# A change to a kernel

A Trainium2 kernel in Tile. Each change is traced through the code before it is run; then its result is given, and at the end why.

## The inputs

From the reference program:

~~~python
D_MODEL = 1024
BATCH = 1
SEQ = 2048
DEPTH = 1
D_MIX = D_MODEL
D_GLA = D_MIX // 2
D_MLA = D_MIX - D_GLA
GLA_HEADS = 4
GLA_DV = D_GLA // GLA_HEADS
GLA_DK = GLA_DV // 2
GLA_QK = GLA_HEADS * GLA_DK
GLA_GATE_RANK = 16
GLA_TAU = 16.0
GLA_CHUNK = 64
MLA_HEADS = 4
MLA_DV = D_MLA // MLA_HEADS
MLA_D_NOPE = 128
MLA_D_ROPE = 64
MLA_Q_RANK = 256
MLA_KV_RANK = 128
ROPE_THETA = 10000.0
Q_BLOCK = 128
RMS_EPS = 1e-6
LN_EPS = 1e-5
DEEPNORM_ALPHA = (2.0 * DEPTH) ** 0.25
DEEPNORM_BETA = (8.0 * DEPTH) ** -0.25
IN_SPLITS = (GLA_QK, GLA_QK, D_GLA, D_GLA, GLA_GATE_RANK, GLA_GATE_RANK,
             MLA_Q_RANK, MLA_KV_RANK, MLA_D_ROPE, D_MLA)
IN_COLS = sum(IN_SPLITS)
kernel_name = "hymba_gla_mla_deepnorm_encoder"
~~~

The reference program's inputs, by name, type and shape:

~~~text
x: float32 [1, 2048, 1024]
positions: int32 [1, 2048]
w_in: float32 [1, 1024, 2528]
gla_wg2_fwd: float32 [1, 16, 256]
gla_bg_fwd: float32 [1, 256]
gla_wg2_bwd: float32 [1, 16, 256]
gla_bg_bwd: float32 [1, 256]
gla_norm_g: float32 [1, 128]
mla_q_norm_g: float32 [1, 256]
mla_w_uq: float32 [1, 256, 768]
mla_kv_norm_g: float32 [1, 128]
mla_w_ukv: float32 [1, 128, 1024]
w_out: float32 [1, 1024, 1024]
ln_g: float32 [1, 1024]
ln_b: float32 [1, 1024]
~~~

## The kernel

This version passes the check below. Parts that the changes do not touch are left out, as marked.

~~~python
import math
from contextlib import ExitStack, contextmanager
import numpy as np
import concourse.bass as bass
import concourse.tile as tile
from concourse import mybir
F32 = mybir.dt.float32
F32R = mybir.dt.float32r
I32 = mybir.dt.int32
AF = mybir.ActivationFunctionType
ALU = mybir.AluOpType
AX = mybir.AxisListType
PSUM = bass.MemoryType.PSUM
DRAM = bass.MemoryType.DRAM
P = 128
# ... lines 16 to 23 left out
QB = 512
NQB = S // QB
# ... lines 26 to 40 left out
PLACE = dict(
# ... lines 42 to 53 left out
    tot=11.2,
    tsum=12.04,
    rcp=13.55,
    keep=14.21,
    oh=12.34,
    ol=12.99,
    y=16.55,
    yc=16.9,
# ... lines 62 to 304 left out
class K:
    def __init__(self, tc, ins, out):
        self.tc, self.nc, self.ins, self.out = tc, tc.nc, ins, out
    def hi(self, dst, src, eng="act"):
        nc = self.nc
        if eng == "act":
            return nc.scalar.activation(dst, src, AF.Copy).ins
# ... lines 312 to 322 left out
    def in_order(self, last, engines=None):
# ... lines 324 to 326 left out
        n = next(k for k in reversed(range(len(traced))) if traced[k] is end) + 1
# ... lines 328 to 338 left out
    def rsqrt_a(self, pool, u, n, name, ps=None):
        nc = self.nc
        l, t, r = (pool.tile([P, n], F32, tag=f"rs_{i}{n}", name=f"{name}_{i}") for i in "ltr")
        if ps is None:
# ... lines 343 to 379 left out
    def load_x(self, c, name, n=1, parts=1):
        xs = []
        for j in range(n):
            xf = self.xfp.tile([P, NK, P], F32, tag="xf", name=f"{name}f{n * c + j}", bufs=2)
            for k in range(0, NK, NK // parts):
                ks = slice(k, k + NK // parts)
# ... lines 386 to 388 left out
    def split_x(self, pool, xs, c, name, eng="pool", parts=1):
# ... lines 390 to 392 left out
        for j, xf in enumerate(xs):
            for k in range(0, NK, NK // parts):
                ks = slice(k, k + NK // parts)
# ... lines 396 to 398 left out
    def run(self):
        tc, nc, ins = self.tc, self.nc, self.ins
        with ExitStack() as top:
            cp = top.enter_context(tc.tile_pool(name="const", bufs=1))
            self.cp = cp
            dp = top.enter_context(tc.tile_pool(name="scr", bufs=1, space=DRAM))
# ... lines 405 to 408 left out
            self.qa_s = [[dp.tile([P, H, QB], F32, name=f"q{p}_s{b}") for p in "hl"] for b in range(NQB)]
            self.qr_s = [[dp.tile([H, 64, QB], F32, name=f"r{p}_s{b}") for p in "hl"] for b in range(NQB)]
            self.gm_s = [dp.tile([P, H, QB], F32, name=f"gm_s{b}") for b in range(NQB)]
            self.oa_s = [dp.tile([P, H, P], F32, name=f"oa_s{c}") for c in range(NCH)]
            self.rope_s = [dp.tile([P, NCH, n, 32], F32, name=f"rope_s{n}") for n in (1, 2)]
            self.r_s = [dp.tile([1, H, QB], F32, name=f"r_s{b}") for b in range(NQB)]
            self.ob_s = [dp.tile([P, H, QB], F32, name=f"ob_s{b}") for b in range(NQB)]
            ident = cp.tile([P, P], F32, name="ident")
            self.ident = ident
# ... lines 418 to 432 left out
            self.wz = top.enter_context(tc.tile_pool(name="wz", bufs=2 * NK + 1, reuse_waits="tile"))
# ... lines 434 to 450 left out
    def rope_angles(self, pos_i, pos_f, invf, hpi):
        V = self.nc.vector
# ... lines 453 to 464 left out
        m1, rest = _trunc(big, 11)
        m2, rest = _trunc(rest, 11)
        m3, m4 = _trunc(rest, 11)
# ... lines 468 to 473 left out
        p1, rest = _trunc(twopi, 15)
        p2, p3 = _trunc(rest, 15)
# ... lines 476 to 493 left out
    def rope_tables(self, hpi):
        tc, nc, V = self.tc, self.nc, self.nc.vector
        keep = tc.keep_in_program_order
        keep(nc.scalar.activation(self.sin[:, :, 1, :], self.sin[:, :, 1, :], AF.Sin))
        keep(nc.scalar.activation(self.cos, self.cos, AF.Sin, scale=-1.0, bias=hpi))
        keep(nc.scalar.preload_act_table_set(EXP_LN))
# ... lines 500 to 502 left out
    def sweep_a(self):
        tc, nc, ins, cp = self.tc, self.nc, self.ins, self.cp
        with ExitStack() as ctx:
# ... lines 506 to 527 left out
            with tc.tile_pool(name="sta", bufs=1, reuse_waits="tile") as sta:
# ... lines 529 to 533 left out
                for g, (c0, n) in enumerate(A_GROUPS):
# ... lines 535 to 544 left out
                    if g == 0:
                        nc.sync.dma_start(self.ident, ins["ident"])
# ... lines 547 to 560 left out
            for i in range(NCH + 1):
# ... lines 562 to 580 left out
                if prev is not None:
                    steps = {(0, 4): ["qk"], (1, 3): ["kt"], (1, 7): ["intra"], (2, 3): ["state"], (2, 7): ["av"]}
                own = {(1, 2): ["lrT"], (1, 5): ["z"]} if i else {(1, 7): ["lrT"], (2, 1): ["z"]}
                for g, (c0, n) in enumerate(A_GROUPS):
# ... lines 585 to 588 left out
                    for k in range(NK):
                        self.mm3(pt[:, :n], xh[:, k, 0], xl[:, k, 0], W[k][0][:, c0:c0 + n],
                                 W[k][1][:, c0:c0 + n], start=(k == 0), stop=(k == NK - 1))
                        for nm in steps.get((g, k), ()):
                            getattr(self, "ga_" + nm)(prev)
                        for nm in own.get((g, k), ()):
# ... lines 595 to 628 left out
    def gate(self, c, xh, xl, pool, wide=False):
# ... lines 630 to 636 left out
        late = pool is self.wl
        u = self.silu(pool, pg, [P, 512], "ub" if late else "gs", f"{c}")
        (self.nc.gpsimd if late else self.store(c)).dma_start(self.u_s[c], u)
    def store(self, c):
        return self.nc.gpsimd if c in STORE_POOL else self.nc.sync
    def t512(self, d, name, dt=F32, bufs=1):
        return d["g1"].tile([P, H, P], dt, tag=name, name=f"{name}_{d['c']}", bufs=bufs)
    def ga_lrT(self, d):
        nc, c = self.nc, d["c"]
        tp = d["tr"].tile([P, 512], F32, tag="tr", name=f"lrT{c}")
        nc.tensor.transpose(tp[:98, :P], d["lr"].bitcast(F32), self.ident)
        d["lrT"] = d["g1"].tile([98, P], F32R, tag="lrT", name=f"lrTs{c}")
        self.hi(d["lrT"], tp[:98, :P])
    def ga_z(self, d):
        nc, c = self.nc, d["c"]
        V, Ac = nc.vector, nc.scalar
# ... lines 653 to 658 left out
        Ac.activation(za, z3, AF.Abs)
        Ac.activation(za, za, AF.Exp, scale=-1.0)
        Ac.activation(za, za, AF.Ln, bias=1.0)
# ... lines 662 to 675 left out
        Ac.activation(E2, b, AF.Exp, scale=-TAU_INV)
        Ac.activation(b, b, AF.Exp, scale=TAU_INV)
        Ac.activation(self.cw[:, c], cl, AF.Exp, scale=TAU_INV)
        d.update(E1=b, E2=E2)
    def ga_qk(self, d):
        nc, c = self.nc, d["c"]
        V = nc.vector
# ... lines 683 to 685 left out
        for h in range(H):
            nc.tensor.transpose(qT[:, h], d["q2"][:, h].rearrange("p a d -> p (a d)"), self.ident)
        kT = d["tr"].tile([P, H, P], F32, tag="tr", name=f"kT{c}")
        for h in range(H):
            nc.tensor.transpose(kT[:, h], d["k2"][:, h].rearrange("p a d -> p (a d)"), self.ident)
# ... lines 691 to 694 left out
        self.store(c).dma_start(self.qd_s[c], f2(qd))
        for r, j in ((slice(0, 64), 0), (slice(64, 128), 1)):
# ... lines 697 to 703 left out
    def ga_kt(self, d):
        nc, c = self.nc, d["c"]
        kt = d["tr"].tile([P, H, P], F32, tag="tr", name=f"kt{c}")
        for h in range(H):
            nc.tensor.transpose(kt[:, h], d["kd"][:, h], self.ident)
# ... lines 709 to 713 left out
    def ga_intra(self, d):
# ... lines 715 to 719 left out
        nc.scalar.activation(At, Ap[:, :, 1], AF.Copy)
# ... lines 721 to 726 left out
    def ga_av(self, d):
# ... lines 728 to 735 left out
        nc.scalar.activation(oi, Op[:, :, 1], AF.Copy)
        nc.vector.tensor_tensor(oi, Op[:, :, 0], oi, ALU.add)
        self.store(c).dma_start(self.oi_s[c], oi.rearrange("p h t -> p (h t)"))
    def ga_state(self, d):
# ... lines 740 to 748 left out
        nc.scalar.activation(Us, Up[:, :, 1], AF.Copy)
        V.tensor_tensor(Us, Up[:, :, 0], Us, ALU.add)
        lo, up = slice(0, 64), slice(64, 128)
        col = lambda j, r: cw[r, j, :, None].to_broadcast([64, H, P])
        G.tensor_tensor(Us, Us, cw[:, 1, :, None].to_broadcast([P, H, P]), ALU.mult)
        self.store(c).dma_start(self.su_s[c][lo], f2(Us)[lo])
        Sm = self.t512(d, "Sm")
        G.tensor_tensor(Sm[up], Sb[up], col(0, up), ALU.mult)
        self.store(c).dma_start(self.su_s[c][up], f2(Sm)[up])
# ... lines 758 to 786 left out
    def sweep_c(self):
        with ExitStack() as ctx:
# ... lines 789 to 798 left out
            def put(n, st, fn, *a, j=None):
                last = st == len(steps) - 1
                p = PLACE_C[n]
                p = (last and PLACE_C_LAST.get(n)) or (not st and PLACE_C_FIRST.get(n)) or p
                todo.append((st + (p if j is None else p[j]), len(todo), fn, a))
# ... lines 804 to 832 left out
    def su_wS(self):
        nc, gq, wqr = self.nc, self.gq, self.wqr
        nc.scalar.activation(gq, gq, AF.Copy, scale=QK_SCALE)
        for ct in range(2):
            nc.scalar.activation(wqr[:, ct], wqr[:, ct], AF.Copy, scale=gq[:, ct:ct + 1])
# ... lines 838 to 879 left out
    def of_step(self, s):
        return s["st"] // 2, slice((s["st"] % 2) * 256, (s["st"] % 2) * 256 + 256)
# ... lines 882 to 919 left out
    def c_sqm(self, d):
        sq = self.w1.tile([P, 256], F32, tag="sqm", name=f"sqm{d['c']}")
        ss = d["ssm"] = self.sm.tile([P, 2], F32, tag="ssm", name=f"ssm{d['c']}")
        Ac = self.nc.scalar
        Ac.activation(sq, d["pm"][:, 0:256], AF.Square, accum_out=ss[:, 0:1])
        Ac.activation(sq[:, 0:P], d["pm"][:, 256:384], AF.Square, accum_out=ss[:, 1:2])
# ... lines 926 to 933 left out
    def c_cq(self, d):
        d["cq"] = self.w1.tile([P, 256], F32, tag="cq", name=f"cq{d['c']}")
        self.nc.scalar.activation(d["cq"], d["pm"][:, 0:256], AF.Copy, scale=d["rm"][:, 0:1])
    def c_ckv(self, d):
        d["ckv"] = self.w1.tile([P, P], F32, tag="ckv", name=f"ckv{d['c']}")
        self.nc.scalar.activation(d["ckv"], d["pm"][:, 256:384], AF.Copy, scale=d["rm"][:, 1:2])
# ... lines 940 to 953 left out
    def c_tm(self, d):
        tp = d["tm"] = self.tr.tile([P, 4, P], F32, tag="tr", name=f"tm{d['c']}")
        for i, src in enumerate((d["cq"][:, 0:P], d["cq"][:, P:2 * P], d["ckv"],
                                 d["krs"].rearrange("p a d -> p (a d)").bitcast(F32))):
            self.nc.tensor.transpose(tp[:, i], src, self.ident)
# ... lines 959 to 984 left out
    def c_tq(self, d):
        tq = d["tq"] = self.tr.tile([P, 4, P], F32, tag="tr", name=f"tq{d['c']}")
        for pr in range(2):
            self.nc.tensor.transpose(tq[:, pr], d["qr"][:, 2 * pr:2 * pr + 2].rearrange("p h d -> p (h d)"), self.ident)
# ... lines 989 to 1013 left out
    def c_M(self, d):
        cw = self.cw[0:64, d["c"]]
        self.nc.gpsimd.tensor_tensor(d["SU"][0:64], d.get("Sf", self.Sf), cw[:, 0, :, None].to_broadcast([64, H, P]),
# ... lines 1017 to 1038 left out
    def c_ss(self, d):
        V = self.nc.vector
# ... lines 1041 to 1051 left out
    def c_ot(self, d):
        d["ot"] = self.tr.tile([P, H, P], F32, tag="tr", name=f"ot{d['c']}")
        for h in range(H):
            self.nc.tensor.transpose(d["ot"][:, h], d["og"][:, h], self.ident)
    def c_oT(self, d):
        d["oT"] = self.w1.tile([P, H, P], F32, tag="oT", name=f"oT{d['c']}")
        self.nc.scalar.activation(d["oT"], d["ot"], AF.Copy, scale=self.gn_c[:, 0:1])
    def c_soT(self, d):
        self.nc.sync.dma_start(self.oa_s[d["c"]], d["oT"])
    def rope(self, dst, src, c, n):
        V = self.nc.vector
# ... lines 1063 to 1079 left out
    def attention(self):
        tc, nc = self.tc, self.nc
        mm = nc.tensor.matmul
        V, G, Ac = nc.vector, nc.gpsimd, nc.scalar
        NP = NKT // 2
        with ExitStack() as ctx:
            qp = self.wz
            sp = ctx.enter_context(tc.tile_pool(name="sp", bufs=NP + 4, reuse_waits="tile"))
            bp = ctx.enter_context(tc.tile_pool(name="bp", bufs=2, reuse_waits="tile"))
            bank = lambda n, bufs=1: ctx.enter_context(tc.tile_pool(name=n, bufs=bufs, space=PSUM, reuse_waits="tile"))
            pM, pO, pX, pA, pS = bank("pM"), bank("pO"), bank("pX"), bank("pA"), bank("pS", 2)
            blocks = [(h, b) for b in range(NQB) for h in range(H)]
            nb = len(blocks)
            stt = [dict(s=[None] * NP) for _ in blocks]
            def fetch(i):
                h, b = blocks[i]
                q = stt[i]["q"] = []
                for p, src in zip("hl", self.qa_s[b]):
                    q.append(qp.tile([P, QB], F32R, tag="wz", name=f"q{p}{i}"))
                    nc.sync.dma_start(q[-1].bitcast(F32), src[:, h])
                for p, src in zip("hl", self.qr_s[b]):
                    q.append(qp.tile([P, QB], F32R, tag="wz", name=f"r{p}{i}"))
                    for r in (slice(0, 64), slice(64, 128)):
                        nc.sync.dma_start(q[-1][r].bitcast(F32), src[h])
            def scores(i, j):
                d = stt[i]
                qh, ql, rh, rl = d["q"]
                ps = d["ps", j] = pS.tile([P, 2, QB], F32, tag="pS", name=f"pS{i}_{j}")
# ... lines 1108 to 1114 left out
            def copy(i, j):
                d = stt[i]
                d["s"][j] = sp.tile([P, 2, QB], F32, tag="s", name=f"s{i}_{j}")
                Ac.activation(d["s"][j], d["ps", j], AF.Copy)
            def smax(i, j):
                d = stt[i]
                s = d["s"][j]
                ps = d.pop(("ps", j))
                src = s if i == 0 else ps
                if j == 0:
                    d["rm"] = bp.tile([P, QB], F32, tag="rm", name=f"rm{i}", bufs=1)
                    V.tensor_tensor(d["rm"], src[:, 0], s[:, 1], ALU.max)
                else:
                    for e in range(2):
                        V.tensor_tensor(d["rm"], src[:, e], d["rm"], ALU.max)
            def tmax(i):
                d = stt[i]
                d["x"] = pX.tile([P, 4, P], F32, tag="x", name=f"mx{i}")
                for e in range(4):
                    nc.tensor.transpose(d["x"][:, e], d["rm"][:, e * P:(e + 1) * P], self.ident)
            def rmax(i):
                d = stt[i]
                d["mc"] = bp.tile([P, 4], F32, tag="mc", name=f"mc{i}")
                V.tensor_reduce(d["mc"], d["x"], AX.X, ALU.max)
            def bmax(i):
                d = stt[i]
                d["mb"] = pM.tile([P, QB], F32, tag="mb", name=f"mb{i}")
                for e in range(4):
                    nc.tensor.transpose(d["mb"][:, e * P:(e + 1) * P], d["mc"][:, e:e + 1].to_broadcast([P, P]),
                                        self.ident)
            def sub(i, j):
                d = stt[i]
                s = d["s"][j]
                V.tensor_tensor(s, s, d["mb"][:, None, :].to_broadcast([P, 2, QB]), ALU.subtract)
            def exp(i, j):
                s = stt[i]["s"][j]
                Ac.activation(s, s, AF.Exp)
            def phi(i, j):
                d = stt[i]
                d["ph", j] = bp.tile([P, 2, QB], F32R, tag="ph", name=f"ph{i}_{j}", bufs=3)
                self.hi(d["ph", j], d["s"][j])
            def plo(i, j):
                d = stt[i]
                d["pl", j] = bp.tile([P, 2, QB], F32R, tag="pl", name=f"pl{i}_{j}", bufs=3)
                self.lo(d["pl", j], d["s"][j], d["ph", j], "pool")
            def acc0(i):
                d = stt[i]
                d["ap"] = pA.tile([P, QB], F32, tag="ap", name=f"ap{i}")
                Ac.activation(d["ap"], d["s"][SUM_DVE[0]][:, 0], AF.Copy)
            def acc(i, j):
                d = stt[i]
                s = d["s"][j]
                if j in SUM_DVE or i == nb - 1:
                    for e in range(2):
                        if j != SUM_DVE[0] or e:
                            V.tensor_tensor(d["ap"], d["ap"], s[:, e], ALU.add)
                elif j == SUM_POOL[1]:
                    d["as"] = bp.tile([P, 2, QB], F32, tag="acc", name=f"acc{i}", bufs=1)
                    G.tensor_tensor(d["as"], d["s"][SUM_POOL[0]], s, ALU.add)
                else:
                    G.tensor_tensor(d["as"], d["as"], s, ALU.add)
            def pv(i, j):
                d = stt[i]
                if j == 0:
                    d["o"] = pO.tile([P, QB], F32, tag="o", name=f"o{i}")
                ph, pl = d.pop(("ph", j)), d.pop(("pl", j))
                for e in range(2):
                    kt = 2 * j + e
                    self.mm3(d["o"], self.vh[:, kt], self.vl[:, kt], ph[:, e], pl[:, e],
                             start=(kt == 0), stop=(kt == NKT - 1))
            def tot(i):
                d = stt[i]
                if i == nb - 1:
                    d["as"] = bp.tile([P, 2, QB], F32, tag="acc", name=f"acc{i}", bufs=1)
                    V.tensor_copy(d["as"][:, 0], d["ap"])
                    return
                V.tensor_tensor(d["ap"], d["ap"], d["as"][:, 1], ALU.add)
                V.tensor_tensor(d["as"][:, 0], d["ap"], d["as"][:, 0], ALU.add)
            def tsum(i):
                d = stt[i]
                d["x"] = pX.tile([P, 4, P], F32, tag="x", name=f"sx{i}")
                for e in range(4):
                    nc.tensor.transpose(d["x"][:, e], d["as"][:, 0, e * P:(e + 1) * P], self.ident)
            def rcp(i):
                d = stt[i]
                rc = bp.tile([P, 4], F32, tag="rc", name=f"rc{i}")
# ... lines 1201 to 1210 stand in the diff
                self.hi(d["oh"], d["o"])
            def ol(i):
                d = stt[i]
                d["ol"] = bp.tile([P, QB], F32R, tag="ofl", name=f"ofl{i}", bufs=1)
                self.lo(d["ol"], d["o"], d["oh"])
            def y(i):
                h, b = blocks[i]
                d = stt[i]
                d["y"] = pX.tile([P, QB], F32, tag="x", name=f"y{i}")
                hs = slice(h * P, (h + 1) * P)
                self.mm3(d["y"], wv_h[:, hs], wv_l[:, hs], d["oh"], d["ol"])
            def yc(i):
                h, b = blocks[i]
                t = bp.tile([P, QB], F32, tag="ofl", name=f"yc{i}", bufs=1)
                Ac.activation(t, stt[i]["y"], AF.Copy)
                nc.sync.dma_start(self.ob_s[b][:, h], t)
            fetch(0)
            fetch(1)
            wv = bp.tile([P, H * P], F32, tag="ofl", name="wvf", bufs=1)
            nc.sync.dma_start(wv, self.ins["wv"])
            wv_h = bp.tile([P, H * P], F32R, name="wv_h", bufs=1)
            wv_l = bp.tile([P, H * P], F32R, name="wv_l", bufs=1)
            Ac.activation(wv, wv, AF.Copy, scale=self.gkv_c[:, 0:1])
            self.hi(wv_h, wv)
            self.lo(wv_l, wv, wv_h, "pool")
            op = OutProj(self, ctx, qp, bp, sp, pS, pM, pX)
            first = [dict(c=c) for c in range(4)]
            todo = []
            def put(place, fn, *a):
                todo.append((place, len(todo), fn, a))
            def at(f, i, j=None):
                p = PLACE_LAST.get(f, PLACE[f]) if i == nb - 1 else PLACE[f]
                return p[j] if isinstance(p, tuple) else p
            own = (("tot", tot), ("tsum", tsum), ("rcp", rcp), ("keep", keep), ("oh", oh), ("ol", ol), ("y", y), ("yc", yc))
            for i in range(nb):
                for j in range(NP):
                    t = NP * i + j
                    put(t, scores, i, j)
                    for n, f in (("copy", copy), ("max", smax), ("sub", sub), ("exp", exp), ("hi", phi), ("lo", plo),
                                 ("pv", pv), ("acc", acc)):
                        if n != "acc" or j != SUM_POOL[0] or i == nb - 1:
                            put(t + at(n, i, j), f, i, j)
                put(NP * i + at("acc0", i), acc0, i)
                for n, f in (("tmax", tmax), ("rmax", rmax), ("bmax", bmax)) + (own if i < nb - 1 else ()):
                    put(NP * i + NP - 1 + at(n, i), f, i)
                if i + 2 < nb:
                    put(NP * i + 4.05, fetch, i + 2)
            out = PLACE_OUT
            end = NP * nb
            for k in range(NK):
                if k < PRE_W:
                    v = NP * (PRE_BLOCK + k)
                    hi, lo = v + out["pre_hi"], v + out["pre_lo"]
                else:
                    hi = end + out["w_hi"] + (k - PRE_W) * out["w_step"]
                    lo = hi + out["w_lo"]
                if k == 0:
                    put(hi - 6, op.fetch_w, k)
                put(hi, op.split_hi, k)
                put(lo, op.split_lo, k)
                if k + 1 < NK:
                    put(lo + 0.01, op.fetch_w, k + 1)
                else:
                    put(max(lo, end + 26) + 0.02, op.load_ln)
                put(end + out["part"][k], lambda k: [op.part(o, k) for o in first[:2]], k)
            for c, o in enumerate(first):
                put(end + (out["lo1"][c - 1] + 0.01 if c else out["hi0"][0] - 6), op.load, o)
                for j in range(2):
                    put(end + out[f"hi{j}"][c], op.hi, o, j)
                    put(end + out[f"lo{j}"][c], op.lo, o, j)
                put(end + out["gate"][c], op.gate, o)
            for c in range(2):
                put(end + out["sum"][c] - 0.01, op.load_res, first[c])
                for n in range(2):
                    put(end + out["sum"][c], op.residual, first[c], n)
                    for k in range(NK):
                        put(end + out["whole"][c] + 0.3 * (NK * n + k), op.part, first[2 + c], k, (n,))
            last = {}
            for _, _, fn, a in sorted(todo, key=lambda e: e[:2]):
                with self.in_order(last):
                    fn(*a)
            late = dict(last)
            fixed = lambda: self.in_order(late, LATE_ORDER)
            rest = {c: o for c, o in enumerate(first)}
            def load(c):
                if c < NCH:
                    rest[c] = dict(c=c)
                    op.load(rest[c])
            def split(c):
                if c < NCH:
                    op.hi(rest[c], 0)
                    op.lo(rest[c], 0)
                    op.gate(rest[c])
                    op.hi(rest[c], 1)
                    op.lo(rest[c], 1)
            with fixed():
                load(4)
# ... lines 1308 to 1334 stand in the diff
        self.single = (pa, "mb"), (pb, "x")
        self.sm = ctx.enter_context(kern.tc.tile_pool(name="smo", bufs=2, reuse_waits="tile"))
        self.raw, self.W, self.gr = {}, {}, {}
    def slot(self, name, dt=F32):
        return self.sp.tile([P, 2, 512], dt, tag="s", name=name)
    def fetch_w(self, k):
        self.raw[k] = self.k.wof.tile([P, D], F32, tag="raw", name=f"wof{k}", bufs=1)
        self.nc.sync.dma_start(self.raw[k], self.k.ins["wO"][k])
    def w_tile(self, p, k):
        if k < PRE_W:
            return self.k.wof.tile([P, D], F32R, tag=f"w{p}", name=f"wo{p}{k}")
        return self.slot(f"wo{p}{k}", F32R).rearrange("p a d -> p (a d)")
    def split_hi(self, k):
        wh = self.w_tile("h", k)
        self.k.hi(wh, self.raw[k])
        self.W[k] = wh,
    def split_lo(self, k):
        wh, = self.W[k]
        wl = self.w_tile("l", k)
        self.k.lo(wl, self.raw[k], wh, "pool")
        self.W[k] = wh, wl
    def load_ln(self):
        self.ln = [self.slot(n) for n in ("lng", "lnb")]
        for t, n in zip(self.ln, ("ln_g", "ln_b")):
            self.nc.sync.dma_start(t, self.k.ins[n].rearrange("p (a d) -> p a d", a=2))
    def load(self, o):
        kern, nc, c = self.k, self.nc, o["c"]
        b, cs = c // 4, slice((c % 4) * P, (c % 4 + 1) * P)
        of = o["of"] = kern.xfp.tile([P, 2, 4, P], F32, tag="xf", name=f"of{c}")
        if c < 4:
            gr = kern.xfp.tile([P, 2, 4, P], F32, tag="xf", name=f"gr{c}")
        else:
            gr = self.gr[c % 2] = self.gr.get(c % 2) or self.slot(f"gr{c}").rearrange("p a (b d) -> p a b d", b=4)
        o["gr"] = gr
        nc.sync.dma_start(of[:, 0], kern.oa_s[c])
        nc.sync.dma_start(gr[:, 0], kern.gm_s[b][:, :, cs])
        nc.sync.dma_start(gr[:, 1], kern.r_s[b][:, :, cs].to_broadcast([P, 4, P]))
        nc.sync.dma_start(of[:, 1], kern.ob_s[b][:, :, cs])
        o["oh"], o["ol"] = [], []
    def gate(self, o):
        of, gr = o["of"], o["gr"]
        for n in range(2):
            self.nc.gpsimd.tensor_tensor(of[:, 1], of[:, 1], gr[:, n], ALU.mult)
    def hi(self, o, j):
        o["oh"].append(self.qp.tile([P, 4, P], F32R, tag="wz", name=f"oh{o['c']}_{j}"))
        self.k.hi(o["oh"][j], o["of"][:, j])
    def lo(self, o, j):
        o["ol"].append(self.qp.tile([P, 4, P], F32R, tag="wz", name=f"ol{o['c']}_{j}"))
        self.k.lo(o["ol"][j], o["of"][:, j], o["oh"][j], "pool")
    def load_res(self, o):
        c = o["c"]
        o["xr"] = self.bp.tile([P, 2, 512], F32, tag="pl", name=f"xr{c}", bufs=3)
        self.nc.sync.dma_start(o["xr"], self.k.ins["x"][c * P:(c + 1) * P].rearrange("p (a d) -> p a d", a=2))
    def banks(self, o):
        c = o["c"]
        if c < 2 or c % 2:
            ps = self.ps.tile([P, 2, 512], F32, tag="pS", name=f"po{c}")
            return [ps[:, 0], ps[:, 1]]
        return [p.tile([P, 512], F32, tag=t, name=f"p{t}{c}") for p, t in self.single]
    def part(self, o, k, ns=(0, 1)):
        wh, wl = self.W[k]
        if "ps" not in o:
            o["ps"] = self.banks(o)
        for n in ns:
            self.k.mm3(o["ps"][n], o["oh"][k // 4][:, k % 4], o["ol"][k // 4][:, k % 4], wh[:, n * 512:(n + 1) * 512],
                       wl[:, n * 512:(n + 1) * 512], start=(k == 0), stop=(k == NK - 1))
    def product(self, o):
        for n in range(2):
            for k in range(NK):
                self.part(o, k, (n,))
            if o["c"] % 2 == 0:
                self.residual(o, n)
        if o["c"] % 2:
            self.residual(o, 0)
            self.residual(o, 1)
    def residual(self, o, n):
        nc, c = self.nc, o["c"]
        if n == 0:
            o["rr"] = self.bp.tile([P, 2, 512], F32, tag="ph", name=f"rr{c}", bufs=3)
            o["bn"] = self.sm.tile([P, 2, 6], F32, tag="bn", name=f"bn{c}")
        rr = o["rr"][:, n]
        nc.vector.scalar_tensor_tensor(rr, o["xr"][:, n], ALPHA, o["ps"][n], ALU.mult, ALU.add)
        nc.vector.bn_stats(o["bn"][:, n], rr)
    def finish(self, o):
        kern, nc, sm = self.k, self.nc, self.sm
        V, Ac = nc.vector, nc.scalar
        c, rr = o["c"], o["rr"]
# ... lines 1422 to 1425 left out
        for n in range(2):
            V.scalar_tensor_tensor(rr[:, n], rr[:, n], mv[:, 0:1], self.ln[0][:, n], ALU.subtract, ALU.mult)
        rs = kern.rsqrt(sm, u, 1, f"ln{c}")
        for n in range(2):
            V.scalar_tensor_tensor(rr[:, n], rr[:, n], rs, self.ln[1][:, n], ALU.mult, ALU.add)
            nc.sync.dma_start(kern.out[c * P:(c + 1) * P, n * 512:(n + 1) * 512], rr[:, n])
def layouts(inputs):
# ... lines 1433 to 1436 left out
    q, k, v, gate, lrf, lrb, cq, ckv, kr, mg = (slice(cols[i], cols[i + 1]) for i in range(10))
# ... lines 1438 to 1468 left out
    a["ident"] = np.eye(P, dtype=np.float32)
# ... lines 1470 to 1491 left out
~~~

## The check

Each version is built for the chip and then run in the instruction-level simulator with its race detector on. The run must end, and the outputs must be finite and agree with the reference within bounds. A version can fail by a data race, a semaphore race, a deadlock, NaN or inf, wrong values, a read of memory that it has not written, or a refusal by the build. The simulator fills memory that was never written with NaN and refuses most reads of bytes that still belong to an earlier tile. Tile gives a tile its slot at its first write; tiles of one tag take their slots in the order in which the code first writes them, while other ready work may be reordered; a deadlock over slots is found when the kernel is built. The race detector takes semaphore waits and drains, with what follows from them, as order. Queue order serves between TensorE's matmuls and transposes, except in the row-tile case below; on another engine it does not order a compute instruction's write after an earlier compute instruction's read, whatever the distance. It also counts as data races, when nothing orders them, two engines on one PSUM bank and 32-partition quadrant, reads included; two matmuls from different row tiles of one tiling mode into one bank and quadrant; and two Pool instructions in which different Q7 cores both read or both write the same 16 partitions, the cores being counted from each operand's start partition. A wait on an engine's compute instruction covers its earlier compute instructions. Most reads of SBUF or PSUM bytes last written under another tensor's name are refused, padding included.

## Change 1, to the kernel above

~~~diff
--- before.py
+++ after.py
@@ -1201,10 +1201,18 @@
                 V.tensor_reduce(rc, d["x"], AX.X, ALU.add)
                 V.reciprocal(rc, rc)
                 d["rc"] = rc
-            def keep(i, e=None):
+            def keep(i):
                 h, b = blocks[i]
-                es = slice(0, 4) if e is None else slice(e, e + 1)
-                Ac.dma_start(self.r_s[b][:, h].rearrange("o (e p) -> p (o e)", p=P)[:, es], stt[i]["rc"][:, es])
+                Ac.dma_start(self.r_s[b][:, h].rearrange("o (e p) -> p (o e)", p=P), stt[i]["rc"])
+            def turn(i):
+                d = stt[i]
+                t = pA.tile([P, QB], F32, tag="ap", name=f"rt{i}")
+                nc.tensor.transpose(t[0:4, 0:P], d["rc"], self.ident)
+                d["rr"] = bp.tile([4, P], F32, tag="ofl", name=f"rr{i}", bufs=1)
+                Ac.activation(d["rr"], t[0:4, 0:P], AF.Copy)
+            def store(i):
+                h, b = blocks[i]
+                nc.sync.dma_start(self.r_s[b][:, h].rearrange("o (e p) -> (o e) p", p=P), stt[i]["rr"])
             def oh(i):
                 d = stt[i]
                 d["oh"] = bp.tile([P, QB], F32R, tag="ofh", name=f"ofh{i}", bufs=1)
@@ -1308,27 +1316,26 @@
                 for c in (2, 3):
                     op.load_res(rest[c])
                 load(5)
+                split(4)
+                load(6)
+                op.load_res(rest[4])
                 for c in (0, 1):
                     op.finish(rest[c])
-                split(4)
-                op.load_res(rest[4])
                 for c in (2, 3):
                     op.residual(rest[c], 0)
                     op.residual(rest[c], 1)
                     op.finish(rest[c])
             for c in range(4, NCH):
                 with fixed():
-                    load(c + 2)
                     split(c + 1)
+                    load(c + 3)
                     if c + 1 < NCH:
                         op.load_res(rest[c + 1])
                     op.product(rest[c])
                     op.finish(rest[c])
                 with self.after(*last.values()), fixed():
-                    for f in {4: (tot, oh, ol), 5: (tsum, rcp), 7: (y, yc)}.get(c, ()):
+                    for f in {4: (tot, oh, ol), 5: (tsum, rcp), 6: (turn, store), 7: (y, yc)}.get(c, ()):
                         f(nb - 1)
-                    if 6 <= c < 10:
-                        keep(nb - 1, c - 6)
 class OutProj:
     def __init__(self, kern, ctx, qp, bp, sp, ps, pa, pb):
         self.k, self.nc, self.qp, self.bp, self.sp, self.ps = kern, kern.nc, qp, bp, sp, ps
~~~

### Trace

1. The diff in order.
 - `keep` loses `e` and stores the whole `rc` [128,4] to `r_s[b][:, h]` on the Act queue.
 - `turn` is new: a TensorE transpose of `rc` into a `pA` tile of tag `ap`, then an Act copy to `rr` [4,128] of `bp` tag `ofl`, bufs=1.
 - `store` is new: a sync DMA of `rr` to `r_s`.
 - In the prelude, `split(4)`, a new `load(6)` and `load_res(rest[4])` now come before `finish(0)` and `finish(1)`. Tags: `wz`, `xf`, `pl` and the reused `gr` tiles.
 - In the loop, `load(c + 2)` before the split becomes `load(c + 3)` after it.
 - In the tail, the four `keep(nb - 1, c - 6)` calls go, and `(turn, store)` runs at c=6.

2. `keep`. The `own` list calls `f, i` only for i < nb-1, so e was None there and `es` was 0:4. The new text gives the same source and destination. No caller with two arguments remains. This closes.

3. `turn`, operands. The input `rc` is [128,4] F32 and `self.ident` is [128,128] F32. The output `t[0:4, 0:P]` has 4 partitions by 128 columns, which is `in.T`. The fp32 output is a 4-byte write inside one 2 KiB bank. Act may read PSUM and write SBUF, and it reads exactly the 4x128 that was written, so the unwritten rest of `t` is never touched. `rc` is written by `rcp(nb-1)` at c=5, one trip earlier, under the same tile name.

4. Is the `ap` bank free at c=6? `ap15` was made by `acc0(15)`, is added to by `acc`, and is last read by `V.tensor_copy(d["as"][:, 0], d["ap"])` in `tot` at c=4. `pA` has one slot, so the transpose waits for that read. The banks are pM 1, pO 1, pX 1, pA 1 and pS 2x2, which makes 8. `OutProj` takes only pS, pM and pX, so nothing else shares the bank. The Act copy waits on the transpose as a tracked read-after-write. No collision.

5. `store`, indices. `r_s[b][:, h]` is [1,512]; `"o (e p) -> (o e) p"` gives [4,128], element (e,p) at 128e+p. `rr[e,p]` is `rc[p,e]`. The old form put `rc[p,e]` at the same place. The values agree, and the shapes match [4,128].

6. Is `r_s` of the last block read before `store`? Block 15 is h=3, b=3. `load(c)` reads b = c//4, so b=3 starts with `load(12)`. With `load(c + 3)` that is traced at c=9. `store` is traced at c=6, and `yc`, which writes `ob_s[3]`, at c=7. Both stand earlier, and Tile tracks the DRAM tiles. `load(11)` at c=8 reads b=2. Order holds with two trips to spare on the later writer.

7. The `ofl` slot. Does `rr` meet a live tile? At c=4 `ol(15)` writes `ofl15` in the single slot; its reader is `self.mm3(d["y"], wv_h[:, hs], wv_l[:, hs], d["oh"], d["ol"])`, traced at c=7, after `turn` at c=6. So the Act copy into `rr` must wait for y(15) on TensorE. A cycle exists if y(15) needs anything behind that Act copy.
 - TensorE before y(15): the transpose of `turn`, then product(7). The transpose waits for `rc` and `ap15`, not for the copy out.
 - product(7) reads `oh7`, `ol7`. These come from `split(7)`, traced at c=6 before `turn`, so ahead of the copy on Act.
 - Its banks are `po7` of pS (odd c). With two slots it needs `po5`, freed by residual(5) at c=5.
 - The `x` slot for `y15` needs `px6`, freed by residual(6) at c=6, before `turn`.
 - `wv_h` and `wv_l` are old; `oh15` was written at c=4.
 - Behind the copy on Act stand `split(8)` and the Act part of finish(7); behind `store` on sync stand load(10), load_res(8) and the two output transfers of finish(7). None feeds product(7) or y(15).
 Thus y(15) can be scheduled ahead of the copy, and the chain is y, then `rr`, then `store`, then `yc`'s tile. First writes of the tag remain `ofl15`, `rr15`, `yc15`. The `fixed()` edges come from a helper with lines left out; its printed dictionary, `late`, is followed here as order within each engine. On that footing no cycle closes.

8. The same slot for `yc`: its Act copy waits for the `store` DMA to read `rr`. `store` waits only for `rr`. On sync, earlier transfers are load(9) and load_res(7), both independent of `yc`. Closed.

9. Prelude, `split(4)` early. `wz` has 17 slots if NK is 8 (D_MODEL 1024 over 128). The first four chunks take 16 and each split takes 4 more. The parts of chunks 0 to 3 were all traced in `todo`, so those tiles are freed by TensorE work that does not wait for finish(0). No hold-up circle.

10. `load_res(rest[4])` early. Tag `pl`, bufs=3: xr0, xr1, xr2, then xr3 and xr4 need two slots back. residual(0) and residual(1) are in `todo`, already traced. The printed lines of `finish` read `rr`, not `xr`. At c=4 `load_res(5)` needs one more slot back; residual(2), which reads xr2, is in the prelude. Closed. For `ph`, rr3 still comes after finish(0), since finish(0) and finish(1) still precede residual(2).

11. The shared `gr` tiles. gr parity 0 is filled by load(4), read by gate(4) in `split(4)`, then refilled by load(6): split first, load after. At c=4: split(5) reads parity 1, then load(7) writes it. At c=9: split(10), then load(12). At c=12: split(13), load(15); c=13 gives load(16), which the guard drops. Had the load stayed in front of the split, it would have overwritten gr(c+1); the swapped lines prevent that, and the write-after-read is tracked because it is one tile.

12. Coverage: load(4), load(5), load(6), then 7 to 15, each once. `of` tiles: before load(c+3), of(c+1) has been read by its split, leaving of(c+2) live, the same depth of two as before. `rest[c + 1]` exists for each split.

13. Weighing. No wrong index, unwritten read or bank conflict appeared. The riskiest new access is the Act write of `rr` into `ofl` while y(15) is still to come; it closes because `split(7)` stands before `turn`, so product(7) and y(15) wait on nothing behind it. The remaining doubt is the unseen `in_order` and the slot scheduler, which would show as a deadlock. The forecast is a pass.

Verdict before the run: it passes the check (chance of passing: 66 in 100).

### Result

The version passed the check. It also gave the right result on a Trainium2 chip.

## Why change 1 passed

A near version deadlocked:

~~~text
DeadlockException: Deadlock detected!
Tile px6_12914 (needed by I-12943, InstMatmult from kernel.py::336) is waiting for a slot of tag 'x' of pool 'pX' (bufs=1); all of that tag's slots are held by sx15_12888.
If the tiles on a line above must be live at the same time, raise bufs= for their tag or give some of them another tag.
  line 1495, in kernel: build(nc, arrays)
  line 1488, in build: with tile.TileContext(nc) as tc:
~~~

From that version to this one:

~~~diff
--- before.py
+++ after.py
@@ -1207,7 +1207,8 @@
             def turn(i):
                 d = stt[i]
-                nc.tensor.transpose(d["x"][0:4, 0], d["rc"], self.ident)
+                t = pA.tile([P, QB], F32, tag="ap", name=f"rt{i}")
+                nc.tensor.transpose(t[0:4, 0:P], d["rc"], self.ident)
                 d["rr"] = bp.tile([4, P], F32, tag="ofl", name=f"rr{i}", bufs=1)
-                Ac.activation(d["rr"], d["x"][0:4, 0], AF.Copy)
+                Ac.activation(d["rr"], t[0:4, 0:P], AF.Copy)
             def store(i):
                 h, b = blocks[i]
~~~

The decisive place is the single slot of tag `x` in `pX`. At c=5 `tsum` writes sx15 there. At c=6 `product(6)` takes `banks`, which for an even chunk gives px6 from the same tag, and its matmuls are traced before `turn`.

In this version the last reader of sx15 is `V.tensor_reduce(rc, d["x"], AX.X, ALU.add)` in `rcp`, traced at c=5, so the slot is free before px6 needs it. The line that keeps this is `t = pA.tile([P, QB], F32, tag="ap", name=f"rt{i}")`: tag `ap` was last read by `V.tensor_copy(d["as"][:, 0], d["ap"])` at c=4, and nothing printed takes it later.

The near version had `nc.tensor.transpose(d["x"][0:4, 0], d["rc"], self.ident)` and an Act read of `d["x"]` instead. That prolonged sx15 to c=6, behind the matmuls of `product(6)`. The message says px6 waits for tag `x`, held by sx15. The only printed difference is `turn`, so the cycle likely runs from the px6 matmul through residual(6) and the Act part of finish(6) to the Act read of `d["x"]` in `turn`, and back. The rule, that a single slot's holder must not have a last access that waits, by data or by an engine's fixed order, for the next tile's first write, fits the message, which names the waiting tile and the holder.

The trace in hindsight. Step 4 decided it: the `ap` bank is free after c=4, so `turn` does not hold the `x` slot and px6 need not wait for it. The forecast of a pass was right, but no step followed sx15 to px6 through `rcp`; step 7 only checked y15 against px6.

Step 7 is false in "it needs `po5`, freed by residual(5)": the order is po0, po1, po3, po5, po7, and with two slots po7 can take po3's, read by residual(3) in the prelude. The conclusion stands.

Step 8 is false in "earlier transfers are load(9) and load_res(7)": finish(6) also issues two output transfers; they do not depend on `yc`.

Step 7 rested on the left-out `in_order`, and step 12 on the unprinted default depth of tag `xf`. The result settles the doubts about `ofl`, the prelude and those helpers for this version.

To carry over. When a tail step reuses an existing PSUM tile of a bufs=1 tag, check whether another tile of that tag is first written between the old last read and the new access. Scratch in a tag with no later tile avoids that hold.
